# A change to a kernel

A Trainium2 kernel in raw Bass for eight cores. Each change is traced through the code before it is run; then its result is given, and at the end why.

## The inputs

From the reference program:

~~~python
D_MODEL = 2048
BATCH = 1
SEQ = 512
DEPTH = 1
MIX_WIDTH = D_MODEL
GLA_HEADS = 4
GLA_DV = MIX_WIDTH // 2 // GLA_HEADS
GLA_DK = GLA_DV // 2
GLA_RANK = 16
GLA_TAU = 16.0
GLA_CHUNK = 64
ATT_HEADS = 16
ATT_HD = (MIX_WIDTH - GLA_HEADS * GLA_DV) // ATT_HEADS
DILATED_PATTERNS = ((128, 1), (512, 4), (2048, 16))
PEER_NKEYS = 128
PEER_EXPERTS = PEER_NKEYS * PEER_NKEYS
PEER_HEADS = 8
PEER_TOPK = 16
PEER_DQ = 256
PEER_TOKEN_BLOCK = 64
EPS = 1e-6
NEG = -1e30
GLA_QK = GLA_HEADS * GLA_DK
GLA_V = GLA_HEADS * GLA_DV
ATT_W = ATT_HEADS * ATT_HD
IN_SPLITS = (GLA_QK, GLA_QK, GLA_V, GLA_V, GLA_RANK, GLA_RANK, ATT_W, ATT_W, ATT_W)
IN_WIDTH = sum(IN_SPLITS)
kernel_name = "hymba_gla_dilated_peer_encoder"
_drawn_inputs = setup_inputs
def setup_inputs(seed: int = 0) -> dict:
    key = jax.random.key(seed)
    ks = jax.random.split(key, 20)
    nrm = lambda k, shape, scale: jax.random.normal(k, shape, jnp.float32) * scale
    L = DEPTH
    return {
        "x": nrm(ks[0], (BATCH, SEQ, D_MODEL), 1.0),
        "norm1_g": 1.0 + nrm(ks[1], (L, D_MODEL), 0.02),
        "w_in": nrm(ks[2], (L, D_MODEL, IN_WIDTH), D_MODEL ** -0.5),
        "gla_gate_up_f": nrm(ks[3], (L, GLA_RANK, GLA_QK), GLA_RANK ** -0.5),
        "gla_gate_bias_f": nrm(ks[4], (L, GLA_QK), 0.1),
        "gla_gate_up_b": nrm(ks[5], (L, GLA_RANK, GLA_QK), GLA_RANK ** -0.5),
        "gla_gate_bias_b": nrm(ks[6], (L, GLA_QK), 0.1),
        "gla_norm_g": 1.0 + nrm(ks[7], (L, GLA_DV), 0.02),
        "att_norm_g": 1.0 + nrm(ks[8], (L, ATT_W), 0.02),
        "w_out": nrm(ks[9], (L, MIX_WIDTH, D_MODEL), MIX_WIDTH ** -0.5),
        "norm2_g": 1.0 + nrm(ks[10], (L, D_MODEL), 0.02),
        "peer_w_q": nrm(ks[11], (L, D_MODEL, PEER_HEADS * PEER_DQ), D_MODEL ** -0.5),
        "peer_sub_keys": nrm(ks[12], (L, PEER_HEADS, 2, PEER_NKEYS, PEER_DQ // 2), (PEER_DQ // 2) ** -0.5),
        "peer_u": nrm(ks[13], (L, PEER_EXPERTS, D_MODEL), D_MODEL ** -0.5),
        "peer_v": nrm(ks[14], (L, PEER_EXPERTS, D_MODEL), 0.5),
        "final_norm_g": 1.0 + nrm(ks[15], (D_MODEL,), 0.02),
    }
def setup_inputs(seed=0):
    import zlib
    import numpy as np
    out = dict(_drawn_inputs(seed))
    spreads = {}
    factors = {}
    for name, (base, spread) in spreads.items():
        noise = np.random.default_rng([zlib.crc32(name.encode()), seed]).standard_normal(out[name].shape)
        drawn = base * np.exp(spread * noise) if base else spread * noise
        out[name] = __import__('jax').numpy.asarray(drawn.astype(out[name].dtype))
    for name, factor in factors.items():
        out[name] = (out[name] * factor).astype(out[name].dtype)
    return out
~~~

## The kernel

This version passes the check below. Parts that the changes do not touch are left out, as marked.

~~~python
from contextlib import ExitStack
import concourse.bass as bass
import numpy as np
from concourse import mybir
F32 = mybir.dt.float32
F32R = mybir.dt.float32r
U32 = mybir.dt.uint32
ALU = mybir.AluOpType
ACT = mybir.ActivationFunctionType
AX = mybir.AxisListType
CORES = 8
P = 128
# ... lines 13 to 17 left out
D = 2048
KD = D // P
HEADS, DK, DV, RANK = 4, 128, 256, 16
DVT = DV // P
ATT_HEADS, HD = 16, 64
PAIRS = ATT_HEADS // 2
# ... lines 24 to 29 left out
BLOCK = 512
QUARTER = 4
XT = KD // QUARTER
LAST = QUARTER - 1
# ... lines 34 to 38 left out
def places(name):
    return tuple(m for m, n in enumerate(ORDER) if n == name)
M_AV, M_GV = (places("av0"), places("av1")), (places("gv0"), places("gv1"))
M_GATE, M_GK, M_AK, M_AB, M_XT = places("gate")[0], places("gk"), places("ak"), places("ab"), places("xt")
M_GQ, M_GR0, M_GR1, M_AQ0, M_AQ1 = OWN_JOBS = (places("gq"), places("gr0"), places("gr1"), places("aq0"), places("aq1"))
OWN_BANKS = (4, 5, 4, 5, 4)
HEAD_BANKS = (3, 0, 1, 2)
M_OG, M_OA, M_Q = places("og"), places("oa"), places("q")[0]
H_END = M_OA[-1]
SPLIT = sorted([M_GATE, *M_GK, *M_AK, *M_AB, *M_XT, *M_AV[0], *M_AV[1]])
# ... lines 49 to 60 stand in the diff
H_BANKS, ATT_BANKS = (0, 1), (2, 3)
N2_BANKS = (6, 7, 0, 1)
GATHERS = [("u", r) for r in range(TOPK)]
for _r in range(ROUNDS - TOPK):
    GATHERS += [("v", _r), ("u", _r + TOPK)]
GATHERS += [("v", _r) for _r in range(ROUNDS - TOPK, ROUNDS)]
C_IDN, C_FOLD = 0, P
C_N1 = 2 * P
C_N2, C_ATT, C_GLA = C_N1 + KD, C_N1 + 2 * KD, C_N1 + 2 * KD + PAIRS
C_SLOPE = C_GLA + DVT
C_EARLIER, C_LATER = C_SLOPE + PAIRS, C_SLOPE + PAIRS + TT
# ... lines 72 to 81 left out
HALF_VALUES = AT * BLOCK
VALUES = HALF_VALUES + 2 * TT * HEADS * OWN
def bank_of(m):
    if m >= M_Q:
        return 2 + (m - M_Q) // 4 % 2
    for job, bank in zip(OWN_JOBS, OWN_BANKS):
        if m in job:
            return bank
    for job, bank in zip(M_GV, (5, 4)):
        if m in job:
            return bank
    if m in M_GK:
        return HEAD_BANKS[M_GK.index(m)]
    if m in M_AK:
        return (3, 2, 4, 4)[M_AK.index(m)]
    return 4
def turn_of(m):
    return LOADS.index(("w", m))
def turn_of_features(i):
    return LOADS.index(("x", i))
FIRST_HALF = KD + D // 2
# ... lines 103 to 138 left out
class Chain:
    def __init__(self, eng, sem):
        self.eng, self.sem, self.n = eng, sem, 0
    def __call__(self, ins):
        self.after(self.mark(ins))
    def mark(self, ins):
        self.n += 1
        ins.then_inc(self.sem, 1)
        return self.n
    def after(self, n):
        self.eng.wait_ge(self.sem, n)
def layer(nc, x_first, x_t, x_tok, x_own, weights, gate_w, peer_u, peer_v, sub_keys, table, gate_up, gate_mask, gate_add, scan_mask, dist, count,
          gain_f, out):
    with ExitStack() as ctx:
        def sb(name, shape, dt=F32):
            return ctx.enter_context(nc.sbuf_tensor(name, shape, dt))
        def sem(name):
            return ctx.enter_context(nc.semaphore(name))
        psum = ctx.enter_context(nc.psum_tensor("psum", [P, 8, T], F32))
        ring = sb("ring", [P, RING, D])
# ... lines 159 to 161 left out
        with nc.sbuf_tensor("w_parts", [P, MORE, D], F32R) as w_parts:
            pass
        ring_more = sb("ring_more", [P, MORE, D])
# ... lines 165 to 173 left out
        y_gla, y_att, y_gained = sb("y_gla", [P, PAIRS, OWN]), own_x[:, 0:PAIRS], own_x[:, PAIRS:KD]
# ... lines 175 to 203 left out
        x_first_t = work[:, 3072:3072 + KD + D]
# ... lines 205 to 221 left out
        x_out, gain_f_t, gain_row = work[:, 0:1024], work[:, 1024:2048], work[0:1, 3072:5120]
# ... lines 223 to 237 left out
        experts = tk(8)[:, 0:ROUNDS].bitcast(U32)
        gates, dots, weight, gelu = [tk(8)[:, 64 * n:64 * n + 64] for n in (1, 2, 3)] + [tk(9)[:, 0:64]]
        top_exp = tk(9)[:, 64:64 + ROUNDS]
        count_up = const[:, C_COUNT:C_COUNT + TOPK]
        small = tk(9)[:, 192:208]
        ss, r2, tk_neg, tk_sum, tk_inv = small[:, 0:2], small[:, 4:5], small[:, 5:6], small[:, 6:7], small[:, 7:8]
        ss_f, r_f, unused_root = small[:, 8:10], small[:, 12:13], small[:, 13:14]
        s_raw = [sem(f"s_raw{n}") for n in range(SLOTS)]
        s_gather = [sem(f"s_gather{n}") for n in range(FIRST_ONCE)]
        s_first_x, s_first_w = [[sem(f"{name}{i}") for i in range(2)] for name in ("s_first_x", "s_first_w")]
        s_first_hi, s_first_lo = sem("s_first_hi"), sem("s_first_lo")
        s_w_hi, s_w_lo, s_tile_done = sem("s_w_hi"), sem("s_w_lo"), sem("s_tile_done")
        s_table, s_gate_tables, s_att_tables, s_late_tables = [sem(n) for n in (
            "s_table", "s_gate_tables", "s_att_tables", "s_late_tables")]
        s_ones, s_act_hi, s_act_lo, s_own_x = sem("s_ones"), sem("s_act_hi"), sem("s_act_lo"), sem("s_own_x")
        s_x_square, s_x_added, s_r_sums, s_inverse, s_rms, s_r_twice = [sem(n) for n in (
            "s_x_square", "s_x_added", "s_r_sums", "s_inverse", "s_rms", "s_r_twice")]
        s_vector_step, s_scalar_step, s_pool_step = sem("s_vector_step"), sem("s_scalar_step"), sem("s_pool_step")
        s_rows_taken, s_turned, s_gq, s_gr, s_silu, s_aq_zero, s_aq = [sem(n) for n in (
            "s_rows_taken", "s_turned", "s_gq", "s_gr", "s_silu", "s_aq_zero", "s_aq")]
        s_gate_taken, s_ext, s_z, s_gate_log, s_la, s_cum, s_decay = [sem(n) for n in (
            "s_gate_taken", "s_ext", "s_z", "s_gate_log", "s_la", "s_cum", "s_decay")]
        s_v_rows, s_decayed, s_scores, s_at_copied, s_at_masked = [sem(n) for n in (
            "s_v_rows", "s_decayed", "s_scores", "s_at_copied", "s_at_masked")]
        s_weighed, s_mix, s_mix_hi, s_mix_lo, s_half_mixed, s_mixed = [sem(n) for n in (
            "s_weighed", "s_mix", "s_mix_hi", "s_mix_lo", "s_half_mixed", "s_mixed")]
        s_head_square, s_head_inverse, s_head_rms, s_gla_y = [sem(n) for n in (
            "s_head_square", "s_head_inverse", "s_head_rms", "s_gla_y")]
        s_ak_taken, s_logits, s_biased, s_max, s_probs, s_probs_turned, s_counted, s_prob_sum = [sem(n) for n in (
            "s_ak_taken", "s_logits", "s_biased", "s_max", "s_probs", "s_probs_turned", "s_counted", "s_prob_sum")]
        s_values, s_y_gained, s_y_att = sem("s_values"), sem("s_y_gained"), sem("s_y_att")
        s_att_square, s_att_sum, s_att_inverse, s_att_rms, s_att_out = [sem(n) for n in (
            "s_att_square", "s_att_sum", "s_att_inverse", "s_att_rms", "s_att_out")]
        s_residual, s_h_part, s_h_rows, s_h_turned, s_h_summed, s_h_gain, s_h_square, s_square_folded, s_n2_turned = [sem(n) for n in (
            "s_residual", "s_h_part", "s_h_rows", "s_h_turned", "s_h_summed", "s_h_gain", "s_h_square", "s_square_folded", "s_n2_turned")]
        s_n2_inverse, s_n2_rms, s_n2, s_q_rows, s_q_turned, s_q_t, s_key_scores, s_key_taken = [sem(n) for n in (
            "s_n2_inverse", "s_n2_rms", "s_n2", "s_q_rows", "s_q_turned", "s_q_t", "s_key_scores", "s_key_taken")]
# ... lines 275 to 282 stand in the diff
        def gathered(eng, g):
            n = FIRST_GATHER + g
            eng.wait_ge(s_gather[place_of(n)], 16 * uses(n))
        def buffer(n):
            p = place_of(n)
            if p >= FIRST_PART:
                part = (*PARTS, *ONCE_PARTS)[p - FIRST_PART]
                return late[:, D * part:D * (part + 1)]
            return ring[:, p] if p < RING else ring_more[:, FREED[p - RING]]
        def features(i):
            return x_first_t[:, KD:KD + D] if i == 0 else buffer(turn_of_features(i))
        def gains_of(k):
            return x_first_t[:, k:k + 1]
        def place_free(eng, n):
# ... lines 297 to 300 left out
            elif last < FIRST_GATHER:
# ... lines 302 to 307 left out
                elif m in SPLIT:
                    eng.wait_ge(s_w_lo, SPLIT.index(m))
                else:
                    eng.wait_ge(s_tile_done, m + 1)
            else:
                what, r = GATHERS[last - FIRST_GATHER]
                eng.wait_ge(s_dot if what == "u" else s_v_round, r + 1)
        @block.sync
        def _(sp):
            for i in range(2):
                c, w = slice(FIRST_HALF * i, FIRST_HALF + D // 2 * i), slice(D // 2 * i, D // 2 * (i + 1))
                sp.dma_start(x_first_t[:, c], x_first[:, c]).then_inc(s_first_x[i], 16)
                sp.dma_start(buffer(0)[:, w], weights[0, :, w]).then_inc(s_first_w[i], 16)
            for n in range(1, FIRST_GATHER):
                place_free(sp, n)
                what, m = LOADS[n]
                if what == "x":
                    src = x_t[m - 1]
                elif m in M_XT:
                    src = x_tok[M_XT.index(m)]
                else:
                    src = gate_w if m == M_GATE else weights[m - sum(t < m for t in (M_GATE, *M_XT))]
# ... lines 330 to 338 stand in the diff
            link = Chain(pool, s_pool_step)
            pool.wait_ge(s_act_lo, QUARTER)
            pool.wait_ge(s_x_square, 2)
            pool.dma_start(up, gate_up).then_inc(s_gate_tables, 16)
            pool.dma_start(gmask, gate_mask).then_inc(s_gate_tables, 16)
            pool.dma_start(gadd, gate_add).then_inc(s_gate_tables, 16)
            pool.dma_start(scan_t, scan_mask).then_inc(s_gate_tables, 16)
# ... lines 346 to 348 left out
                pool.wait_ge(s_at_copied, 2 * (h + 1))
                for b in range(2):
                    for d in range(2):
                        nc.gpsimd.affine_select(out=at[:, b, d], in_=at[:, b, d], compare_op=ALU.is_ge, fill=0.0, base=-1 if b > d else 0,
                                                pattern=[[1 - 2 * d, OWN]], channel_multiplier=2 * d - 1).then_inc(s_at_masked, 1)
            pool.wait_ge(s_mix_lo, HEADS)
            pool.dma_start(dist_t, dist).then_inc(s_att_tables, 16)
# ... lines 356 to 368 stand in the diff
            for g, (what, r) in enumerate(GATHERS):
                n = FIRST_GATHER + g
                pool.wait_ge(s_experts, r // EIGHT + 1)
                place_free(pool, n)
                pool.indirect_dma_start(buffer(n), None, peer_u if what == "u" else peer_v,
                                        bass.IndirectOffsetOnAxis(experts[:, r:r + 1], 0)).then_inc(s_gather[place_of(n)], 16)
        @block.scalar
        def _(eng):
            link = Chain(eng, s_scalar_step)
            def split(m):
                n, w = turn_of(m), SPLIT.index(m)
# ... lines 380 to 383 left out
            def root(dst, inverted, count_of, done):
                eng.wait_ge(inverted, count_of)
                nc.scalar.activation(dst, dst, ACT.Sqrt).then_inc(done, 1)
# ... lines 387 to 394 left out
            def value_rows(b):
                eng.wait_ge(s_rms, 1)
                eng.wait_ge(s_tile_done, M_AV[b][-1] + 1)
                for s in range(AT):
                    nc.scalar.activation(vbuf[:, HALF_VALUES * b + BLOCK * s:HALF_VALUES * b + BLOCK * (s + 1)], psum[:, s], ACT.Copy, scale=r_tok[:, s:s + 1]).then_inc(s_v_rows, 1)
            def gate_logs(h):
# ... lines 401 to 405 left out
                link(nc.scalar.activation(la, la, ACT.Exp, scale=-1.0))
                nc.scalar.activation(la, la, ACT.Ln, bias=1.0).then_inc(s_gate_log, 1)
            def gate_exps(h):
# ... lines 409 to 413 left out
                for d in range(2):
                    block = in_time(decay[:, n, T * d:T * d + P])
                    link.mark(nc.scalar.activation(grow[:, d], block, ACT.Exp, bias=mid[:, n, 0, d:d + 1], scale=-1.0 / TAU))
                    last = link.mark(nc.scalar.activation(q_local[:, d], in_time(decay[:, n, T * d:T * d + P])[:, 0], ACT.Exp, bias=mid[:, n, 1, d:d + 1], scale=1.0 / TAU))
                link.after(last)
                nc.scalar.activation(decay[:, n], decay[:, n], ACT.Exp, scale=1.0 / TAU).then_inc(s_decay, 1)
            def copy_at(h):
# ... lines 421 to 425 left out
                for b in range(2):
                    nc.scalar.activation(at[:, b], psum[0:OWN, HEAD_BANKS[h], HALF * b:HALF * b + P].rearrange("p (d q) -> p d q", q=OWN),
                                         ACT.Copy, scale=r_twice[0:OWN, 2 * b:2 * b + 1]).then_inc(s_at_copied, 1)
# ... lines 429 to 436 left out
            def head_rows(b):
                root(g_r[:, b:b + 1], s_head_inverse, b + 1, s_head_rms)
                eng.wait_ge(s_head_rms, b + 1)
                nc.scalar.activation(rows[:, 0:256], psum[:, bank_of(M_GV[b][0]), 0:DV], ACT.Copy, scale=g_r[:, b:b + 1]).then_inc(s_rows_taken, 1)
# ... lines 441 to 443 left out
            def top_exps(b):
                eng.wait_ge(s_top, b + 1)
                nc.scalar.activation(top_exp[:, TOPK * b:TOPK * (b + 1)], top, ACT.Exp, bias=tk_neg, scale=r2, accum_out=tk_sum).then_inc(s_top_exp, 1)
            def squares(i):
                if i:
                    eng.wait_ge(s_x_added, i)
                nc.scalar.activation(sq, features(i), ACT.Square).then_inc(s_x_square, 1)
            def features_hi(k):
                nc.scalar.activation(act_hi[:, k], features(k // QUARTER)[:, BLOCK * (k % QUARTER):BLOCK * (k % QUARTER + 1)],
                                     ACT.Copy, scale=gains_of(k)).then_inc(s_act_hi, 1)
            eng.wait_ge(s_ones, 1)
            nc.scalar.activation(a_r, ones[:, 0:1], ACT.Copy)
            for n in range(2):
                eng.wait_ge(s_first_x[n], 16)
                for i in (2 * n, 2 * n + 1):
                    features_hi(i)
                eng.wait_ge(s_first_w[n], 16)
                for i in (2 * n, 2 * n + 1):
# ... lines 462 to 474 stand in the diff
            value_rows(0)
            gate_logs(0)
            split(M_GK[1])
            gate_exps(0)
            gate_logs(1)
            take_rows(0)
            split(M_GK[2])
# ... lines 482 to 511 left out
            split(M_AK[0])
            value_rows(1)
            split(M_AK[1])
# ... lines 515 to 517 left out
            split(M_AK[2])
            exps(1)
            split(M_AK[3])
# ... lines 521 to 523 left out
            for i in range(1, QUARTER):
                split(M_AB[i])
            for a in range(ALONE, PAIRS):
                exps(a)
            root(a_r, s_att_inverse, 1, s_att_rms)
            for i in range(2):
                eng.wait_ge(s_h_rows, i + 1)
                if i:
# ... lines 532 to 539 stand in the diff
                        eng.wait_ge(s_q_turned, b) if b else eng.wait_ge(s_turned, len(OWN_JOBS) + 2)
                        nc.scalar.copy(rows[:, :], psum[:, bank_of(M_Q + 4 * b)]).then_inc(s_q_rows, 1)
                        if 1 <= b < 3:
                            top_exps(b - 1)
                    if m == TURN_Q[b]:
                        eng.wait_ge(s_q_turned, b + 1)
                        if b:
# ... lines 547 to 552 stand in the diff
                            nc.scalar.activation(n2[:, BLOCK * j:BLOCK * (j + 1)], psum[:, N2_BANKS[j]], ACT.Copy, scale=r2).then_inc(s_n2, 1)
            for b in range(HEAD_BLOCKS):
                if b < 2:
                    top_exps(2 + b)
                c = slice(TOPK * b, TOPK * (b + 1))
                eng.wait_ge(s_dot, TOPK * (b + 1))
                nc.scalar.activation(gelu[:, c], dots[:, c], ACT.Gelu).then_inc(s_gelu, 1)
            for i in range(2):
                eng.wait_ge(s_gain_spread, i + 1)
                nc.scalar.copy(gain_f_t[:, BLOCK * i:BLOCK * (i + 1)], psum[:, 2 + i]).then_inc(s_gain_rows, 1)
            eng.wait_ge(s_n2_rms, 1)
            nc.scalar.activation(unused_root, r2, ACT.Sqrt)
            for i in range(2):
                eng.wait_ge(s_v_round, ROUNDS + i)
                if i:
# ... lines 568 to 573 stand in the diff
                return [w[:, SPLIT.index(m) % 2].rearrange("p (k c) -> p k c", c=columns) for w in (w_hi, w_lo)]
            def column_tile(m):
                hi, lo = parts(m, P)
                o = psum[:, bank_of(m)]
                if m == M_GATE:
                    for k in range(KD):
                        between(m, k)
# ... lines 581 to 592 left out
            def four_columns_tile(m, q):
                hi, lo = parts(m, BLOCK)
                for i in range(QUARTER):
                    between(m, i)
                    k = QUARTER * q + i
                    for j in (3, 0, 1, 2):
                        o, c = psum[:, AB_BANKS[j], 0:SEEN], slice(P * j, P * (j + 1))
                        if k == 0:
                            pe.wait_ge((s_biased, s_counted, s_y_att, s_ak_taken)[j], ALONE)
# ... lines 602 to 605 left out
            def row_tile(m, q):
                hi, lo = parts(m, BLOCK)
# ... lines 608 to 620 left out
            def mixed_tile(m):
                hi, lo = parts(m, BLOCK)
                j = M_XT.index(m)
                for f in range(QUARTER):
# ... lines 625 to 627 left out
                    o, c = psum[:, 6 + f // 2, 256 * (f % 2):256 * (f % 2 + 1)], slice(P * f, P * (f + 1))
# ... lines 629 to 635 left out
            def own_tile(m, first, last_part, features, bank, tokens):
                landed(pe, turn_of(m))
                tile_in = buffer(turn_of(m)).rearrange("p (k c) -> p k c", c=BLOCK)
# ... lines 639 to 643 left out
            def head_values(m, b, q):
                landed(pe, turn_of(m))
                tile_in = buffer(turn_of(m)).rearrange("p (k c) -> p k c", c=BLOCK)
                for i in range(QUARTER):
                    for e in range(2):
                        c = 256 * i + OWN * (2 * b + e)
                        last = nc.tensor.matmul(psum[OWN * e:OWN * (e + 1), bank_of(m), 0:DV], mixed(q)[:, c:c + OWN],
                                                tile_in[:, i, DV * e:DV * (e + 1)], start=(q == 0 and i == 0), stop=(q == LAST and i == LAST))
                last.then_inc(s_tile_done, 1)
            def out_tile(m, y, banks, first, closed):
                landed(pe, turn_of(m))
                tile_in = buffer(turn_of(m))
                for i in range(2):
                    for e in range(2):
                        c = 2 * e + i
                        last = nc.tensor.matmul(psum[OWN * e:OWN * (e + 1), banks[i]], y, tile_in[:, BLOCK * c:BLOCK * (c + 1)],
# ... lines 660 to 667 left out
            def before(m):
# ... lines 669 to 676 left out
                elif m == M_GR1[0]:
                    pe.wait_ge(s_gq, 1)
                elif m == M_AQ0[0]:
# ... lines 680 to 693 left out
                elif m == M_AK[1]:
                    pe.wait_ge(s_v_rows, 2 * AT)
                elif m == M_AK[2]:
                    pe.wait_ge(s_gla_y, 2)
                elif m == M_AK[3]:
# ... lines 699 to 702 left out
                    pe.wait_ge(s_gla_y, 2)
                elif m in M_OA:
                    if m == M_OA[0]:
                        pe.wait_ge(s_ak_taken, 2)
                    pe.wait_ge(s_y_gained, M_OA.index(m) + 1)
                elif M_Q <= m < M_Q + QUARTER:
                    pe.wait_ge(s_h_gain, m - M_Q + 1)
# ... lines 710 to 716 stand in the diff
                elif m == M_GK[1] and k == 3:
                    turn(0)
                elif m == M_GK[1] and k == 13:
                    z(2)
                elif m == M_GK[1] and k == 14:
                    scores(0)
                elif m == M_GK[2] and k == 5:
# ... lines 724 to 728 left out
                elif m == M_GK[3] and k == 9:
                    turn(1)
                elif m == M_AV[1][0] and k == 1:
                    turn(2)
                elif m == M_XT[2] and k == 2:
                    turn(3)
                elif m == M_AV[1][1] and k == 1:
# ... lines 736 to 754 stand in the diff
                elif m == M_OG[2]:
                    pair_a(3)
                elif m == M_OA[2]:
                    pair_b(3)
                elif m == M_OG[3]:
                    pair_c(3)
                elif m == M_OA[3]:
# ... lines 762 to 787 left out
            def tile(m):
                if m in SPLIT[1:]:
                    pe.wait_ge(s_w_lo, SPLIT.index(m))
                before(m)
                if m == M_GATE or m in M_GK or m in M_AK:
                    column_tile(m)
                elif m in M_AB:
                    four_columns_tile(m, M_AB.index(m))
                elif m in M_XT:
                    mixed_tile(m)
                elif m in M_OG:
                    k = M_OG.index(m)
                    out_tile(m, y_gla[:, k], H_BANKS, k == 0, k == PAIRS - 1)
                elif m in M_OA:
                    a = M_OA.index(m)
                    out_tile(m, y_gained[:, a], ATT_BANKS, a == 0, a == PAIRS - 1)
                elif m >= M_Q:
                    q = (m - M_Q) % 4
                    own_tile(m, q == 0, q == LAST, K_ORDER[q], bank_of(m), lambda k: h_gain[:, k])
                else:
                    for job in M_AV:
                        if m in job:
                            row_tile(m, job.index(m))
                    for b, job in enumerate(M_GV):
                        if m in job:
                            head_values(m, b, job.index(m))
                    for job, bank in zip(OWN_JOBS, OWN_BANKS):
                        if m in job:
                            q = job.index(m)
                            own_tile(m, q == 0, q == LAST, q, bank, lambda k: own_x[:, k])
# ... lines 818 to 832 left out
            def z(h):
# ... lines 834 to 836 left out
                c = slice(DK * h, DK * (h + 1))
# ... lines 838 to 856 left out
            def pair_b(a):
                pe.wait_ge(s_probs, a + 1)
                if a == ALONE:
                    pe.wait_ge(s_ak_taken, ALONE + 2)
# ... lines 861 to 865 left out
            def pair_c(a):
                pe.wait_ge(s_counted, a + 1)
                if a == ALONE:
                    pe.wait_ge(s_ak_taken, ALONE + 3)
                if a:
                    pe.wait_ge(s_y_att, a)
                else:
                    pe.wait_ge(s_v_rows, 2 * AT)
                    pe.wait_ge(s_gla_y, 1)
                def probs(s, e):
                    return prob_t[a % 2][:, P * s + OWN * e:P * s + OWN * (e + 1)]
                halves = [slice(HD * e, HD * (e + 1)) for e in range(2)]
# ... lines 878 to 885 stand in the diff
                    for s in range(AT):
                        for e, half in enumerate(halves):
                            last = nc.tensor.matmul(psum[half, 5, OWN:2 * OWN], ones[:, 0:HD], probs(s, e), start=(s == 0), stop=(s == AT - 1))
                last.then_inc(s_values, 1)
            def turn_h(i):
                pe.wait_ge(s_h_rows, i + 1)
                for f in range(4):
                    c = BLOCK * i + P * f
                    last = nc.tensor.matmul(psum[:, 6 + i, P * f:P * (f + 1)], h_rows[:, c:c + P], idn, start=True, stop=True)
                last.then_inc(s_h_turned, 1)
            def sum_h(i):
                pe.wait_ge(s_n2, 3 + i)
                nc.tensor.matmul(psum[:, H_BANKS[i]], idn, h_rows[:, BLOCK * i:BLOCK * (i + 1)], start=True, stop=False).then_inc(s_h_summed, 1)
# ... lines 899 to 904 left out
            def across_halves(sums, done):
                for i in range(2):
                    last = nc.tensor.matmul(psum[:, 4, BLOCK - 1:BLOCK], fold, sums[:, i:i + 1], start=(i == 0), stop=(i == 1))
                last.then_inc(done, 1)
            def keep_busy(n):
                for _ in range(n):
                    nc.tensor.matmul(psum[:, 7, 0:P], ones[:, :], ones[:, :], start=True, stop=True)
            pe.wait_ge(s_ones, 1)
            keep_busy(WARM_UP)
# ... lines 914 to 928 stand in the diff
                        pe.wait_ge(s_q_t, b + 1)
                        pe.wait_ge(s_late_tables, 16)
                        if b:
                            pe.wait_ge(s_key_taken, b)
                        for e in range(2):
                            for c in range(2):
                                to = 256 * (b % 2) + NKEYS * c
                                last = nc.tensor.matmul(psum[OWN * e:OWN * (e + 1), 5, to:to + NKEYS],
# ... lines 937 to 942 stand in the diff
                if m == KEY_Q[1]:
                    for i in range(2):
                        sum_h(i)
            pe.wait_ge(s_gain_f, 16)
            pe.wait_ge(s_q_rows, HEAD_BLOCKS)
            for i in range(2):
                for e in range(2):
                    c = 2 * e + i
                    last = nc.tensor.matmul(psum[OWN * e:OWN * (e + 1), 2 + i], ones[0:1, 0:OWN], gain_row[:, BLOCK * c:BLOCK * (c + 1)], start=True, stop=True)
                last.then_inc(s_gain_spread, 1)
            for g, (what, r) in enumerate(GATHERS):
# ... lines 954 to 960 left out
                for i in range(2):
                    for e in range(2):
                        c = 2 * e + i
                        last = nc.tensor.matmul(psum[OWN * e:OWN * (e + 1), H_BANKS[i]], spread[:, b % 2, k], v_rows[:, BLOCK * c:BLOCK * (c + 1)],
                                                start=False, stop=(r == ROUNDS - 1))
                    if i or r == ROUNDS - 1:
                        last.then_inc(s_v_round, 1)
            pe.wait_ge(s_x2_square, 2)
            across_halves(ss_f, s_x2_folded)
        @block.vector
        def _(dve):
            link = Chain(dve, s_vector_step)
            def rest(m):
                w = SPLIT.index(m)
                dve.wait_ge(s_w_hi, w)
                if m == M_GATE:
# ... lines 977 to 982 left out
            def inverse(ms, width, dst, done):
                link(nc.vector.tensor_scalar(dst, ms, 1.0 / width, EPS, ALU.mult, ALU.add))
                nc.vector.reciprocal(dst, dst).then_inc(done, 1)
# ... lines 986 to 988 left out
            def decays(h):
# ... lines 990 to 1002 left out
                for c, near in enumerate((NEAR_1, NEAR_2)):
# ... lines 1004 to 1041 left out
            def mix_low(h):
                dve.wait_ge(s_mix_hi, h + 1)
                c = slice(OWN * h, OWN * (h + 1))
                nc.vector.tensor_tensor(mix_lo[:, :, c], mix, mix_hi[:, :, c].bitcast(F32), ALU.subtract).then_inc(s_mix_lo, 1)
            def own_queries(b):
                dve.wait_ge(s_turned, 4 + b)
                for e in range(2):
                    r = slice(HD * e, HD * (e + 1))
# ... lines 1050 to 1053 left out
            def add_squares(i):
                dve.wait_ge(s_x_square, i + 1)
                link(nc.vector.tensor_tensor(sq[:, 0:2 * T], sq[:, 0:2 * T], sq[:, 2 * T:4 * T], ALU.add))
                if i:
                    link(nc.vector.tensor_tensor(sq_sum, sq_sum, sq[:, 0:T], ALU.add))
                    last = nc.vector.tensor_tensor(sq_sum, sq_sum, sq[:, T:2 * T], ALU.add)
                else:
                    last = nc.vector.tensor_tensor(sq_sum, sq[:, 0:T], sq[:, T:2 * T], ALU.add)
                last.then_inc(s_x_added, 1)
                dve.wait_ge(s_x_added, i + 1)
            def features_lo(k):
                dve.wait_ge(s_act_hi, k + 1)
                nc.vector.scalar_tensor_tensor(
                    out=act_lo[:, k], in0=features(k // QUARTER)[:, BLOCK * (k % QUARTER):BLOCK * (k % QUARTER + 1)],
                    scalar=gains_of(k), in1=act_hi[:, k].bitcast(F32), op0=ALU.mult, op1=ALU.subtract).then_inc(s_act_lo, 1)
            for n in range(2):
                dve.wait_ge(s_first_x[n], 16)
                for i in (2 * n, 2 * n + 1):
                    features_lo(i)
                dve.wait_ge(s_first_w[n], 16)
                for i in (2 * n, 2 * n + 1):
# ... lines 1075 to 1086 stand in the diff
                found = []
                for values, cut, best, where in searches:
                    apart()
                    found.append(link.mark(nc.vector.max(best[:, 0:EIGHT], values)))
                for (values, cut, best, where), n in zip(searches, found):
                    link.after(n)
                    apart()
# ... lines 1094 to 1109 left out
            def expert_ids(b, c):
                c8, n = slice(EIGHT * c, EIGHT * (c + 1)), EIGHT * (c + 1)
# ... lines 1112 to 1121 left out
            def route(b):
                dve.wait_ge(s_key_scores, b + 1)
                c16 = slice(TOPK * b, TOPK * (b + 1))
# ... lines 1125 to 1129 left out
                few = pair_cut[:, 0:EIGHT * EIGHT]
                link(nc.vector.tensor_tensor(few.rearrange("p (a b) -> p a b", b=EIGHT), val[:, 0, 0:EIGHT].unsqueeze(2).broadcast_to([P, EIGHT, EIGHT]),
                                             val[:, 1, 0:EIGHT].unsqueeze(1).broadcast_to([P, EIGHT, EIGHT]), ALU.add))
                if b:
                    dve.wait_ge(s_top_exp, b)
                apart()
                link(nc.vector.max(top[:, 0:EIGHT], few))
# ... lines 1137 to 1142 stand in the diff
                                             val[:, 1].unsqueeze(1).broadcast_to([P, TOPK, TOPK]), ALU.add))
                apart()
                link(nc.vector.match_replace(pair_cut, top[:, 0:EIGHT], pair_sum, LOW))
                apart()
                link(nc.vector.max(top[:, EIGHT:TOPK], pair_cut))
                apart()
                link(nc.vector.max_index(place[:, EIGHT:TOPK], top[:, EIGHT:TOPK], pair_cut))
                expert_ids(b, 1)
                if b == 0:
                    dve.wait_ge(s_n2_rms, 1)
                nc.vector.tensor_scalar(tk_neg, top[:, 0:1], -1.0, r2, ALU.mult, ALU.mult).then_inc(s_top, 1)
# ... lines 1154 to 1165 left out
            def mixed_rows(j):
                for i in range(2):
                    dve.wait_ge(s_tile_done, M_XT[j] + 1) if i else dve.wait_ge(s_half_mixed, j + 1)
                    k = QUARTER * j + 2 * i
                    nc.vector.tensor_tensor(mixed(j)[:, BLOCK * i:BLOCK * (i + 1)].rearrange("p (k q) -> p k q", k=2),
                                            psum[:, 6 + i].rearrange("p (k q) -> p k q", k=2),
                                            across(const[:, C_N1 + k:C_N1 + k + 2], 256), ALU.mult).then_inc(s_mixed, 1)
            def head_inverse(b):
                dve.wait_ge(s_head_square, b + 1)
                inverse(g_r[:, b:b + 1], DV, g_r[:, b:b + 1], s_head_inverse)
# ... lines 1176 to 1184 left out
            def take_keys(a):
                if a < ALONE:
                    dve.wait_ge(s_tile_done, M_AK[a] + 1)
                    bank = bank_of(M_AK[a])
                else:
                    dve.wait_ge(s_tile_done, M_AB[-1] + 1)
                    bank = AB_BANKS[a - ALONE]
                if 2 <= a < ALONE + 2:
# ... lines 1193 to 1204 left out
            def count_probs(a):
                dve.wait_ge(s_probs_turned, a + 1)
                if a >= 2:
                    dve.wait_ge(s_values, a - 1)
# ... lines 1209 to 1211 left out
            def values(a):
                dve.wait_ge(s_values, a + 1)
# ... lines 1214 to 1222 left out
                else:
                    link(nc.vector.tensor_tensor(pair_sq, y_att[:, a], y_att[:, a], ALU.mult))
                    last = nc.vector.tensor_tensor(att_sq, att_sq, pair_sq, ALU.add)
                    link(last) if a < PAIRS - 1 else last.then_inc(s_att_square, 1)
            rest(M_GATE)
            dve.wait_ge(s_r_sums, 1)
            link.mark(nc.vector.tensor_scalar(r_bc, psum[:, 5], 1.0 / D, EPS, ALU.mult, ALU.add))
            link(nc.vector.tensor_scalar(r_tok, psum[:, 6, 0:TT], 1.0 / D, EPS, ALU.mult, ALU.add))
# ... lines 1231 to 1238 left out
            dve.wait_ge(s_tile_done, M_GATE + 1)
            dve.wait_ge(s_gate_tables, 64)
            nc.vector.tensor_tensor(in_time(ext), stored(psum[:, bank_of(M_GATE)]), stored(r_bc), ALU.mult).then_inc(s_gate_taken, 1)
# ... lines 1242 to 1291 left out
            rest(M_AK[0])
            gla_out(0)
            rest(M_AK[1])
# ... lines 1295 to 1299 left out
            rest(M_AK[2])
# ... lines 1301 to 1303 left out
            rest(M_AK[3])
# ... lines 1305 to 1318 left out
            for a in range(ALONE, PAIRS):
# ... lines 1320 to 1334 left out
            for i in range(2):
                part = x_res[:, BLOCK * i:BLOCK * (i + 1)]
                nc.vector.tensor_tensor(part, psum[:, H_BANKS[i]], part, ALU.add).then_inc(s_h_part, 1)
            dve.wait_ge(s_att_sum, 1)
            inverse(psum[:, 5, P:P + 1], ATT_HEADS * HD, a_r, s_att_inverse)
            dve.wait_ge(s_att_rms, 1)
            dve.wait_ge(s_h_part, 2)
            for i in range(2):
                dve.wait_ge(s_tile_done, H_END + 1) if i else dve.wait_ge(s_att_out, 1)
                c = slice(BLOCK * i, BLOCK * (i + 1))
                nc.vector.scalar_tensor_tensor(out=h_rows[:, c], in0=psum[:, ATT_BANKS[i]], scalar=a_r, in1=x_res[:, c],
                                               op0=ALU.mult, op1=ALU.add).then_inc(s_h_rows, 1)
# ... lines 1347 to 1354 stand in the diff
            for b in range(HEAD_BLOCKS):
                if b == 1:
                    route(3)
                for g, (what, r) in enumerate(GATHERS):
                    if what == "u" and r // TOPK == b:
                        if r == EARLY_DOTS:
                            route(2)
                        gathered(dve, g)
                        row = buffer(FIRST_GATHER + g)
                        nc.vector.scalar_tensor_tensor(out=row, in0=row, scalar=1.0, in1=n2, op0=ALU.mult, op1=ALU.mult,
                                                       accum_out=dots[:, r:r + 1]).then_inc(s_dot, 1)
                c16 = slice(TOPK * b, TOPK * (b + 1))
                dve.wait_ge(s_gelu, b + 1)
                dve.wait_ge(s_gates, b + 1)
                link(nc.vector.tensor_tensor(weight[:, c16], gelu[:, c16], gates[:, c16], ALU.mult))
                if b >= 2:
# ... lines 1371 to 1384 stand in the diff
def quarter_tiles(w):
    n = w.shape[1] // BLOCK
    return w.reshape(4, QUARTER, P, n, BLOCK).transpose(3, 0, 2, 1, 4).reshape(n, 4, P, D)
def weight_tiles(a):
    w_in = a["w_in"][0]
    qk, vg, att = HEADS * DK, HEADS * DV, ATT_HEADS * HD
    at = np.cumsum([0, qk, qk, vg, vg, RANK, RANK, att, att, att])
    gq, gk, gv, gr, gf, gb, aq, ak, av = [w_in[:, at[n]:at[n + 1]] for n in range(9)]
    tiles = np.empty((NTILES, P, D), np.float32)
    tiles[list(M_GK)] = column_tiles(gk)
    tiles[list(M_AK)] = column_tiles(ak[:, :BLOCK])
    tiles[list(M_AB)] = quarter_tiles(ak[:, BLOCK:])[0]
# ... lines 1397 to 1400 left out
    tiles[[*M_OG, *M_OA]] = a["w_out"][0].reshape(KD, P, D)
    tiles[M_Q:] = quarter_tiles(a["peer_w_q"][0])[:, list(K_ORDER)].reshape(16, P, D)
    return np.ascontiguousarray(tiles[[m for m in range(NTILES) if m not in M_XT and m != M_GATE]])
def core_tables(core, a):
# ... lines 1405 to 1408 left out
    before = start - 2 * np.arange(1, pairs_before + 1)
# ... lines 1410 to 1418 left out
    earlier, after = local < start, local >= start + BLOCK_TOKENS
# ... lines 1420 to 1426 left out
    gate, up = np.zeros((D, P), np.float32), np.zeros((P, HEADS * DK), np.float32)
# ... lines 1428 to 1455 left out
def layout(a):
    x = a["x"][0]
    col = lambda v: v.reshape(-1, P).T
    slopes = (2.0 ** (-8.0 * np.arange(1, ATT_HEADS + 1) / ATT_HEADS)).astype(np.float32).reshape(PAIRS, 2)
    eye = np.eye(P, dtype=np.float32)
    half = np.eye(OWN, dtype=np.float32)
    shared = {
        "weights": weight_tiles(a), "peer_u": a["peer_u"][0], "peer_v": a["peer_v"][0],
        "sub_keys": np.ascontiguousarray(a["peer_sub_keys"][0].reshape(2 * PEER_HEADS, NKEYS, P).transpose(2, 0, 1).reshape(P, 2 * PEER_HEADS * NKEYS)),
        "gain_f": a["final_norm_g"].reshape(1, D)}
    cores = []
    for c in range(CORES):
        order, earlier, later, back, own = core_tables(c, a)
# ... lines 1469 to 1472 left out
        cores.append({
            **shared, **own, "table": np.ascontiguousarray(table), "x_own": np.concatenate([x[order[:OWN], :D // 2], x[order[:OWN], D // 2:]]),
            "x_first": np.ascontiguousarray(np.concatenate([col(a["norm1_g"][0]), tiles[0]], axis=1)), "x_t": np.ascontiguousarray(tiles[1:]),
            "x_tok": np.ascontiguousarray(x[order].reshape(TT, P, XT, BLOCK).transpose(2, 1, 0, 3).reshape(XT, P, TT * BLOCK))})
# ... lines 1477 to 1479 left out
def kernel(**inputs):
# ... lines 1481 to 1485 left out
    out = nc.dram_tensor("out", (P, D // 2), F32, kind="ExternalOutput").ap()
    layer(nc, *args, out)
    r = run_bass_kernel_spmd(nc, cores, core_ids=list(range(CORES)))
    rows = np.empty((T, D), np.float32)
    for c in range(CORES):
        own = BLOCK_TOKENS * (c // 2) + c % 2 + 2 * np.arange(OWN)
        rows[own[::-1] if c % 2 else own] = r.results[c]["out"].reshape(2, OWN, D // 2).transpose(1, 0, 2).reshape(OWN, D)
    return rows.reshape(1, T, D)
~~~

## The check

Each version is built for the chip and then run in the instruction-level simulator with its race detector on. The run must end, and the outputs must be finite and agree with the reference within bounds. A version can fail by a data race, a semaphore race, a deadlock, NaN or inf, wrong values, a read of memory that it has not written, or a refusal by the build. The simulator fills memory that was never written with NaN and refuses most reads of bytes that still belong to an earlier tile. The race detector takes semaphore waits and drains, with what follows from them, as order. Queue order serves between TensorE's matmuls and transposes, except in the row-tile case below; on another engine it does not order a compute instruction's write after an earlier compute instruction's read, whatever the distance. It also counts as data races, when nothing orders them, two engines on one PSUM bank and 32-partition quadrant, reads included; two matmuls from different row tiles of one tiling mode into one bank and quadrant; and two Pool instructions in which different Q7 cores both read or both write the same 16 partitions, the cores being counted from each operand's start partition. A wait on an engine's compute instruction covers its earlier compute instructions. Most reads of SBUF or PSUM bytes last written under another tensor's name are refused, padding included.

## Change 1, to the kernel above

~~~diff
--- before.py
+++ after.py
@@ -49,12 +49,13 @@
 LOADS = ([("w", 0)] + [(what, i) for i in range(1, XT) for what in ("w", "x")]
          + [("w", m) for m in range(XT, NTILES)])
 ALONE = len(M_AK)
+POOL_SUMS = (0, 3, 5, 6)
 AB_BANKS = (6, 7, 5, 4)
 HEAD_BLOCKS = PEER_HEADS // 2
 K_ORDER = (0, 2, 1, 3)
 TURN_Q = (M_Q + LAST,) + tuple(min(M_Q + 4 * b + 4, NTILES - 1) for b in range(1, HEAD_BLOCKS))
 KEY_Q = (M_Q + LAST,) + tuple(min(M_Q + 4 * b + 5, NTILES - 1) for b in range(1, HEAD_BLOCKS))
-WARM_UP = 26
+WARM_UP = 2
 EARLY_DOTS = 4
 EIGHT = TOPK // 2
 ROUNDS = HEAD_BLOCKS * TOPK
@@ -275,8 +276,8 @@
         s_apart, s_top, s_top_exp, s_experts, s_gates = [sem(n) for n in (
             "s_apart", "s_top", "s_top_exp", "s_experts", "s_gates")]
         s_dot, s_gelu, s_spread, s_v_round = [sem(n) for n in ("s_dot", "s_gelu", "s_spread", "s_v_round")]
-        s_x2_square, s_x2_folded, s_f_inverse, s_f_rms, s_final, s_gain_f, s_gain_spread, s_gain_rows, s_out = [sem(n) for n in (
-            "s_x2_square", "s_x2_folded", "s_f_inverse", "s_f_rms", "s_final", "s_gain_f", "s_gain_spread", "s_gain_rows", "s_out")]
+        s_x2_square, s_x2_folded, s_f_inverse, s_f_rms, s_final, s_final_2, s_gained, s_gain_f, s_gain_spread, s_gain_rows, s_out = [sem(n) for n in (
+            "s_x2_square", "s_x2_folded", "s_f_inverse", "s_f_rms", "s_final", "s_final_2", "s_gained", "s_gain_f", "s_gain_spread", "s_gain_rows", "s_out")]
         block = ctx.enter_context(nc.Block())
         def landed(eng, n):
             eng.wait_ge(s_raw[place_of(n)], 16 * uses(n))
@@ -330,9 +331,8 @@
                 sp.dma_start(buffer(n), src).then_inc(s_raw[place_of(n)], 16)
             sp.wait_ge(s_tile_done, NTILES)
             sp.dma_start(gain_row, gain_f).then_inc(s_gain_f, 16)
-            for i in range(2):
-                sp.wait_ge(s_final, i + 1)
-                sp.dma_start(out[:, BLOCK * i:BLOCK * (i + 1)], x_out[:, BLOCK * i:BLOCK * (i + 1)]).then_inc(s_out, 16)
+            sp.wait_ge(s_final, 1)
+            sp.dma_start(out[:, 0:BLOCK], x_out[:, 0:BLOCK]).then_inc(s_out, 16)
             sp.wait_ge(s_out, 32)
         @block.gpsimd
         def _(pool):
@@ -356,13 +356,13 @@
             pool.dma_start(work[:, 2560:2560 + AT * OWN], count).then_inc(s_att_tables, 16)
             pool.wait_ge(s_tile_done, M_GV[1][-1] + 1)
             pool.dma_start(x_res, x_own).then_inc(s_residual, 16)
-            for a in range(PAIRS - 1):
-                if a == ALONE:
+            for n, a in enumerate(POOL_SUMS):
+                if n == 2:
                     pool.wait_ge(s_tile_done, M_AB[2] + 1)
                     pool.dma_start(late[:, 4096:6144], sub_keys).then_inc(s_late_tables, 16)
                 pool.wait_ge(s_counted, a + 1)
-                if a:
-                    pool.wait_ge(s_values, a)
+                if n:
+                    pool.wait_ge(s_values, POOL_SUMS[n - 1] + 1)
                 p = prob_t[a % 2]
                 link(nc.gpsimd.tensor_tensor(prob_sum, p[:, 0:P], p[:, P:2 * P], ALU.add))
                 nc.gpsimd.tensor_tensor(prob_sum, prob_sum, p[:, 2 * P:3 * P], ALU.add).then_inc(s_prob_sum, 1)
@@ -462,13 +462,13 @@
                     c = slice(BLOCK * i, BLOCK * (i + 1))
                     nc.scalar.copy(w_hi[:, 0, c], buffer(0)[:, c]).then_inc(s_first_hi, 1)
             eng.dma_start(const[:, :], table).then_inc(s_table, 16)
-            squares(0)
             for i in range(1, XT):
                 split(i)
                 landed(eng, turn_of_features(i))
                 for k in range(QUARTER * i, QUARTER * (i + 1)):
                     features_hi(k)
-                squares(i)
+                squares(i - 1)
+            squares(LAST)
             split(M_GATE)
             root(r_all[:, :], s_inverse, 1, s_rms)
             split(M_GK[0])
@@ -532,8 +532,6 @@
                     eng.wait_ge(s_h_square, i)
                 nc.scalar.activation(junk, h_rows[:, BLOCK * i:BLOCK * (i + 1)], ACT.Square, accum_out=ss[:, i:i + 1]).then_inc(s_h_square, 1)
             for m in range(M_Q, NTILES):
-                if m == M_Q + 1:
-                    root(r2, s_n2_inverse, 1, s_n2_rms)
                 for b in range(HEAD_BLOCKS):
                     if m == M_Q + 4 * b + LAST:
                         eng.wait_ge(s_tile_done, m + 1)
@@ -547,6 +545,7 @@
                             eng.wait_ge(s_key_scores, b)
                         nc.scalar.copy(q_t, psum[:, 4, 0:256]).then_inc(s_q_t, 1)
                     if m == KEY_Q[b] and b == 0:
+                        root(r2, s_n2_inverse, 1, s_n2_rms)
                         eng.wait_ge(s_n2_rms, 1)
                         for j in range(4):
                             eng.wait_ge(s_n2_turned, j + 1)
@@ -568,6 +567,11 @@
                     eng.wait_ge(s_x2_square, i)
                 nc.scalar.activation(junk, psum[:, H_BANKS[i]], ACT.Square, accum_out=ss_f[:, i:i + 1]).then_inc(s_x2_square, 1)
             root(r_f, s_f_inverse, 1, s_f_rms)
+            eng.wait_ge(s_f_rms, 1)
+            eng.wait_ge(s_gained, 2)
+            nc.scalar.activation(x_out[:, BLOCK:2 * BLOCK], x_out[:, BLOCK:2 * BLOCK], ACT.Copy, scale=r_f).then_inc(s_final_2, 1)
+            eng.wait_ge(s_final_2, 1)
+            eng.dma_start(out[:, BLOCK:2 * BLOCK], x_out[:, BLOCK:2 * BLOCK]).then_inc(s_out, 16)
         @block.tensor
         def _(pe):
             def parts(m, columns):
@@ -710,7 +714,7 @@
                 elif m > M_Q + 4 and (m - M_Q) % 4 == 0:
                     pe.wait_ge(s_q_rows, (m - M_Q) // 4 - 1)
             def between(m, k):
-                if m == LAST and k == LAST:
+                if m == M_GATE and k == 2:
                     sum_squares()
                 elif m == M_GK[0] and k == 6:
                     z(0)
@@ -736,19 +740,19 @@
                     turn(4)
                 elif m == M_AV[1][3] and k == 2:
                     turn_heads(0)
-                elif m == M_AK[1] and k == 5:
+                elif m == M_AK[1] and k == 7:
                     turn_heads(1)
                 for a in range(ALONE - 1):
                     if m == M_AK[a + 1] and k == 2 and a:
                         pair_a(a)
-                    if m == M_AK[a + 1] and k == (7 if a else 3):
+                    if m == M_AK[a + 1] and k == (7 if a else 5):
                         pair_b(a)
-                    if m == M_AK[a + 1] and k == (14 if a else 10):
+                    if m == M_AK[a + 1] and k == (14 if a else 12):
                         pair_c(a)
             def after(m):
                 if m == M_GQ[1]:
                     z(1)
-                elif m == M_AQ0[1]:
+                elif m == M_GR1[3]:
                     scores(3)
                 elif m == M_GV[1][2]:
                     pair_a(0)
@@ -878,8 +882,8 @@
                 for s in range(AT):
                     for e, half in enumerate(halves):
                         nc.tensor.matmul(psum[half, 5, 0:OWN], av[:, a // 4, s, a % 4, half], probs(s, e), start=(s == 0), stop=(s == AT - 1))
-                if a < PAIRS - 1:
-                    pe.wait_ge(s_prob_sum, a + 1)
+                if a in POOL_SUMS:
+                    pe.wait_ge(s_prob_sum, POOL_SUMS.index(a) + 1)
                     for e, half in enumerate(halves):
                         last = nc.tensor.matmul(psum[half, 5, OWN:2 * OWN], ones[:, 0:HD], prob_sum[:, OWN * e:OWN * (e + 1)], start=True, stop=True)
                 else:
@@ -914,15 +918,12 @@
             for m in range(NTILES):
                 tile(m)
                 after(m)
-                if m == M_Q + 1:
-                    pe.wait_ge(s_h_square, 2)
-                    across_halves(ss, s_square_folded)
                 for b in range(HEAD_BLOCKS):
                     if m == TURN_Q[b]:
                         pe.wait_ge(s_q_rows, b + 1)
                         if b:
                             pe.wait_ge(s_q_t, b)
-                        else:
+                        if b == 1:
                             pe.wait_ge(s_n2_inverse, 1)
                         folded(psum[:, 4]).then_inc(s_q_turned, 1)
                     if m == KEY_Q[b]:
@@ -937,6 +938,9 @@
                                                         q_t[:, OWN * (2 * e + c):OWN * (2 * e + c + 1)], keys[:, 2 * (2 * b + e) + c],
                                                         start=True, stop=True)
                         last.then_inc(s_key_scores, 1)
+                        if b == 0:
+                            pe.wait_ge(s_h_square, 2)
+                            across_halves(ss, s_square_folded)
                 if m == KEY_Q[0] + 1:
                     for j in range(4):
                         turn_n2(j)
@@ -1075,12 +1079,12 @@
                     dve.wait_ge(s_first_hi, i + 1)
                     c = slice(BLOCK * i, BLOCK * (i + 1))
                     nc.vector.tensor_tensor(w_lo[:, 0, c], buffer(0)[:, c], w_hi[:, 0, c].bitcast(F32), ALU.subtract).then_inc(s_first_lo, 1)
-            add_squares(0)
             for i in range(1, XT):
                 rest(i)
                 for k in range(QUARTER * i, QUARTER * (i + 1)):
                     features_lo(k)
-                add_squares(i)
+                add_squares(i - 1)
+            add_squares(LAST)
             def apart():
                 dve.sem_inc(s_apart, 1)
             def best_eight(searches):
@@ -1137,6 +1141,9 @@
                 apart()
                 link(nc.vector.max_index(place[:, 0:EIGHT], top[:, 0:EIGHT], few))
                 expert_ids(b, 0)
+                if b == 0:
+                    dve.wait_ge(s_square_folded, 1)
+                    inverse(psum[:, 4, BLOCK - 1:BLOCK], D, r2, s_n2_inverse)
                 next_eight(searches)
                 link.mark(nc.vector.tensor_copy(idx_f[:, :, EIGHT:TOPK], idx[:, :, EIGHT:TOPK]))
                 link(nc.vector.tensor_tensor(pair_sum.rearrange("p (a b) -> p a b", b=TOPK), val[:, 0].unsqueeze(2).broadcast_to([P, TOPK, TOPK]),
@@ -1347,8 +1354,6 @@
             for i in range(2):
                 for e in range(2):
                     gained_h(i, e)
-            dve.wait_ge(s_square_folded, 1)
-            inverse(psum[:, 4, BLOCK - 1:BLOCK], D, r2, s_n2_inverse)
             for b in range(2):
                 route(b)
             dve.wait_ge(s_n2, 4)
@@ -1371,14 +1376,16 @@
                     dve.wait_ge(s_v_round, TOPK * (b - 1))
                 nc.vector.tensor_tensor(spread[:, b % 2], fold[:, 0:OWN].unsqueeze(1).broadcast_to([P, TOPK, OWN]),
                                         across(weight[:, c16], OWN), ALU.mult).then_inc(s_spread, 1)
+            dve.wait_ge(s_gain_rows, 2)
+            for i in range(2):
+                c = slice(BLOCK * i, BLOCK * (i + 1))
+                dve.wait_ge(s_x2_square, i + 1)
+                nc.vector.tensor_tensor(x_out[:, c], psum[:, H_BANKS[i]], gain_f_t[:, c], ALU.mult).then_inc(s_gained, 1)
             dve.wait_ge(s_x2_folded, 1)
             inverse(psum[:, 4, BLOCK - 1:BLOCK], D, r_f, s_f_inverse)
             dve.wait_ge(s_f_rms, 1)
-            dve.wait_ge(s_gain_rows, 2)
-            for i in range(2):
-                c = slice(BLOCK * i, BLOCK * (i + 1))
-                nc.vector.scalar_tensor_tensor(out=x_out[:, c], in0=psum[:, H_BANKS[i]], scalar=r_f, in1=gain_f_t[:, c],
-                                               op0=ALU.mult, op1=ALU.mult).then_inc(s_final, 1)
+            dve.wait_ge(s_gained, 1)
+            nc.vector.tensor_scalar(x_out[:, 0:BLOCK], x_out[:, 0:BLOCK], r_f, None, ALU.mult).then_inc(s_final, 1)
 def column_tiles(w):
     n = w.shape[1] // P
     return w.reshape(KD, P, n, P).transpose(2, 1, 0, 3).reshape(n, P, D)
~~~

### Trace

1. The hunks, in order.
 - Constants: `POOL_SUMS = (0, 3, 5, 6)` is new, and `WARM_UP` goes from 26 to 2 (bank 7).
 - Semaphores: `s_final_2` and `s_gained` are added.
 - sync: only the first half of `out` is stored.
 - gpsimd: the `prob_sum` loop runs over `POOL_SUMS`, and the `sub_keys` load moves to `n == 2`.
 - scalar: `squares(i)` runs one feature block later; `root(r2, ...)` moves to `KEY_Q[0]`; the second half of `x_out` is scaled and stored here.
 - tensor: `sum_squares` moves to M_GATE, k = 2. In M_AK[1] the turns and pairs shift in k. `scores(3)` goes after M_GR1[3]. `pair_c` sums on PE for pairs outside `POOL_SUMS`. `across_halves(ss, ...)` moves behind the first key scores, and a wait moves to b = 1.
 - vector: `add_squares` is delayed, the `r2` inverse moves into `route(0)`, and the final multiply is split.

2. Pool sums. Trips are n=0 a=0, n=1 a=3, n=2 a=5, n=3 a=6. The waits are `s_counted` 1, 4, 6, 7 and `s_values` none, 1, 4, 6. `s_prob_sum` reaches 1, 2, 3, 4, and PE waits for `POOL_SUMS.index(a) + 1`, which is 1, 2, 3, 4.
 Can `prob_sum` be overwritten while PE reads it? Trip n waits for the values of the previous member, and that increment sits on the last matmul after the `prob_sum` read. Closed.
 Can `prob_t[a % 2]` be refilled under the Pool? `count_probs(a)` waits for `s_values` a-1, so pair a-2 has completed, and for a member that completion implies its Pool sum. Closed.

3. PE sums for a = 1, 2, 4, 7. The `else` loops over s and writes `psum[half, 5, OWN:2 * OWN]` with start at s = 0. The value group in columns 0:OWN has already stopped, so clearing its bits harms nothing. The two halves lie in different quadrants, and the Trainium skill's PSUM page makes groups there independent. The contraction uses all 128 rows, so there are no separate row tiles. `s_values` still rises once per pair.
 Can the `sub_keys` move hang? Pair 4 no longer needs the Pool. Pair 5 needs M_AB[2], and pairs from `ALONE` on use keys that wait for M_AB[-1], so that tile is already done. Closed.

4. Delayed squares. Scalar: split 1, hi 4..7, sq0; split 2, hi 8..11, sq1; split 3, hi 12..15, sq2, sq3. DVE: rest 1, lo 4..7, add0; rest 2, lo, add1; rest 3, lo, add2, add3. `squares(1)` waits `s_x_added` 1 (add0), sq2 waits 2 (add1), sq3 waits 3 (add2). Each add precedes, on DVE, anything that needs a later square, so there is no cycle. The single `sq` is not refilled before its add.
 Pool's `s_x_square` wait of 2 still covers `squares(0)`, the reader of `x_first_t`. The feature branch of `place_free` is left out; delaying x1's square needs x2 to have landed, with only w2 loaded between them.

5. `sum_squares` in M_GATE. `column_tile` prints `between(m, k)` for every k of M_GATE. DVE runs `rest(M_GATE)` before it waits for `s_r_sums`, and scalar runs `split(M_GATE)` before `root(r_all, ...)`. So M_GATE is fed before anyone waits on the sums. The gate uses bank 4; DVE reads the sums from banks 5 and 6. The body of `sum_squares` is left out. Its order against the DVE write had to be there before too, since `add_squares(LAST)` came after the last `features_lo`. Two warm-up matmuls instead of 26 alter nothing that any printed line reads.

6. M_AK[1]: the old order is pair_b(0) at 3, turn_heads(1) at 5, pair_c(0) at 10; the new one is 5, 7, 12. Order is kept, and all k are below 16.

7. `scores(3)` after M_GR1[3]. Could it precede M_GK[3], whose keys it needs? `ORDER` is left out. Turn 1 sits in M_GK[3] and turn 2 in M_AV[1][0]; that fits GR1 after M_GK[3] but does not prove it. Bank 2 (`HEAD_BANKS[3]`) is not used by the GR or AQ0 jobs. No printed line makes the decay wait on AQ0[0] or AQ0[1]. Nothing shown fails; the order remains unseen.

8. `r2` chain at M_Q+3. PE waits `s_q_rows` 1 and writes bank 4; scalar copies `q_t`. PE waits `s_q_t` 1, writes key scores to bank 5 and increments `s_key_scores`, then waits `s_h_square` 2 and runs `across_halves` into bank 4, column 511. The scalar read of bank 4 finished before that, through `s_q_t`. DVE enters `route(0)` on `s_key_scores` 1, then waits `s_square_folded` 1 and reads bank 4. Scalar's `root` waits `s_n2_inverse`. `route(0)` needs `s_n2_rms` only at its end.
 Next PE write of bank 4: TURN_Q[1] = M_Q+8, now behind `s_n2_inverse` 1, so DVE's read is covered. `s_q_rows` 2 needs scalar past the n2 copies, which need `turn_n2` at M_Q+4; PE reaches that with no wait on the second block. No cycle.
 Did the removed b = 0 wait protect an older DVE read of bank 4 or 5? `before` waits `s_h_gain` 1 to 4, which come after DVE's earlier key and inverse reads. Closed.

9. Inverse inside `route`. `inverse` links its first step and increments on the reciprocal; scalar and the later `tk_neg` wait on its result. The following `next_eight` does not take `r2`. One PSUM input with an immediate scale is legal on DVE.

10. Final multiply. The i = 0 read of bank 0 waits `s_x2_square` 1, after scalar's square of that bank; i = 1 waits 2. `s_v_round` = ROUNDS is reached on the last bank 0 matmul, while PE may still write bank 1, another bank. `gain_f_t` is covered by `s_gain_rows` 2.
 Does the early `x_out` write hit a PE operand? `spread` holds 2 × 16 × 64 = 2048 columns, so it cannot lie wholly in `work[:, 0:1024]`, and columns 1024:2048 are filled while spread is live. `junk` is left out: its second write now overlaps the first `x_out` write, so an alias would race. No printed line shows one.

11. Output. Scalar waits `s_f_rms` 1 and `s_gained` 2, scales columns 512:1024, waits `s_final_2` and issues the store. DVE waits `s_f_rms` and `s_gained` 1, scales 0:512, and sync stores on `s_final`. Each engine owns its half. Both operands of `tensor_scalar` are SBUF with a [P, 1] fp32 scalar, a legal form. `s_out` 32 needs both full increments of 16, so DMAs from two queues cannot satisfy it early; the Trainium skill's DMA page says only a full increment means landed.

12. No printed line yields a failure. The riskiest new access is the DVE read of bank 4 inside `route(0)`, closed by the `s_n2_inverse` wait moved to b = 1. Unseen risks are tile order for `scores(3)` (a hang) and the place of `junk` (a race). The forecast is that the version passes.

Verdict before the run: it passes the check (chance of passing: 75 in 100).

### Result

The version passed the check.

## Why change 1 passed

A near version failed with a data race:

~~~text
PsumBankConflict: PSUM bank conflict (core 0): Activation READ(psum) and the earlier DVE READ(psum) both use PSUM bank 0, partitions 0-31, and nothing orders them: the earlier instruction is DVE instruction #511 and engine Activation is only synchronized with DVE instructions through #510.
Prior Instruction I-4532 : DVE TensorTensor wait:S[s_v_round]>=64 out=[dt.float32@work_set:[[6656, 128], [1, 512]]] in=[dt.float32@psum_set:[[4096, 128], [1, 512]], dt.float32@work_set+1024:[[6656, 128], [1, 512]]] op=AluOpType.mult  update:S[s_gained]++1
[cut]
~~~

From that version to this one:

~~~diff
--- before.py
+++ after.py
@@ -715,5 +715,5 @@
                     pe.wait_ge(s_q_rows, (m - M_Q) // 4 - 1)
             def between(m, k):
-                if m == LAST and k == LAST:
+                if m == M_GATE and k == 2:
                     sum_squares()
                 elif m == M_GK[0] and k == 6:
@@ -1380,5 +1380,5 @@
             for i in range(2):
                 c = slice(BLOCK * i, BLOCK * (i + 1))
-                dve.wait_ge(s_v_round, ROUNDS + i)
+                dve.wait_ge(s_x2_square, i + 1)
                 nc.vector.tensor_tensor(x_out[:, c], psum[:, H_BANKS[i]], gain_f_t[:, c], ALU.mult).then_inc(s_gained, 1)
             dve.wait_ge(s_x2_folded, 1)
~~~

The easiest place to break was the early gain multiply on DVE. It reads `psum[:, H_BANKS[i]]`, banks 0 and 1, which the scalar engine also reads for `ACT.Square`. Two engines reading one bank and quadrant count as a conflict; the check's statement, the Trainium skill's PSUM page and the message agree, reads against reads included.

In this version `dve.wait_ge(s_x2_square, i + 1)` makes DVE wait for the square of that same bank. While DVE reads bank 0 here, the only PSUM read the scalar engine can still make is that of bank 1, and DVE takes bank 1 at count 2.

The near version waited on `s_v_round`, `ROUNDS + i`: 64, then 65. The scalar engine waits on the same counts, so both may start on bank 0 together. The message names that pair: DVE I-4532, `wait:S[s_v_round]>=64`, `update:S[s_gained]++1`, against an Activation read of bank 0, partitions 0-31, with Activation synchronized only through DVE #510 while the multiply is #511. The wait hunk separates the two. In the kernel before the change DVE's final multiply read these banks only after `s_x2_folded` and `s_f_rms`, which follow both squares.

On a chip. No chip run of this version is shown, and a pass in the simulator leaves that open.

The trace in hindsight. Step 10 decided the case: "the i = 0 read of bank 0 waits `s_x2_square` 1, after scalar's square of that bank". Its count holds: `s_v_round` reaches 64 on the last bank 0 matmul and 65 on the bank 1 one. Step 12 ranked the bank 4 read in `route(0)` as riskiest; the near version's run broke at bank 0, which step 10 had already closed.

Steps 4, 5, 7 and 10 rested partly on left-out lines: `place_free`, the body of `sum_squares`, `ORDER`, and the place of `junk`. The pass settles for the check that `scores(3)` causes no hang and that `junk` does not race with `x_out`.

To carry over. When a PSUM read is moved earlier on one engine, list the other engines' reads of the same bank and wait on the reader's completion, not only on the count that says the last write is done.
